# A change to a kernel

A Trainium2 kernel in raw Bass. Each change is traced through the code before it is run; then its result is given, and at the end why.

## The inputs

From the reference program:

~~~python
D_MODEL = 1024
BATCH = 1
SEQ = 1024
DEPTH = 1
DEC_BATCH = 8
DEC_SEQ = 1
PAST_LEN = 1024
PAGE_SIZE = 128
CHUNK = 128
A_GROUPS = 8
A_GROUP_DIM = 64
A_WIDTH = A_GROUPS * A_GROUP_DIM
HEAD_DIM = 64
HEADS_PER_GROUP = 4
DILATION_GROUPS = ((128, 1), (512, 4), (2048, 16))
N_DGROUPS = len(DILATION_GROUPS)
B_QK_WIDTH = N_DGROUPS * HEADS_PER_GROUP * HEAD_DIM
B_OUT_WIDTH = HEADS_PER_GROUP * HEAD_DIM
ROPE_THETA = 10000.0
IN_SPLITS = (A_WIDTH, 2 * A_WIDTH, 2 * A_WIDTH + B_QK_WIDTH, 2 * A_WIDTH + 2 * B_QK_WIDTH,
             2 * A_WIDTH + 3 * B_QK_WIDTH, 2 * A_WIDTH + 3 * B_QK_WIDTH + D_MODEL)
IN_WIDTH = 2 * A_WIDTH + 3 * B_QK_WIDTH + 2 * D_MODEL
N_EXPERT_GROUPS = 4
EXPERTS_PER_GROUP = 8
N_EXPERTS = N_EXPERT_GROUPS * EXPERTS_PER_GROUP
TOP_K = 2
D_EXPERT = 512
MOE_BLOCK = 128
EPS = 1e-6
kernel_name = 'gated_gmlp_dilated_swa_hiermoe_step'
~~~

The reference program's inputs, by name, type and shape:

~~~text
x_prompt: float32 [1, 1024, 1024]
x_sample: float32 [8, 1, 1024]
cache_kv_g0: float32 [1, 8, 128, 2, 4, 64]
cache_kv_g1: float32 [1, 8, 512, 2, 4, 64]
cache_kv_g2: float32 [1, 8, 1024, 2, 4, 64]
norm1_g: float32 [1, 1024]
w_in: float32 [1, 1024, 5376]
b_in: float32 [1, 5376]
a_ln_g: float32 [1, 512]
a_ln_b: float32 [1, 512]
w_spatial: float32 [1, 8, 128, 128]
b_spatial: float32 [1, 8, 128]
w_a_proj: float32 [1, 512, 1024]
w_b_proj: float32 [1, 256, 1024]
w_o: float32 [1, 1024, 1024]
norm2_g: float32 [1, 1024]
w_group_router: float32 [1, 1024, 4]
b_group_router: float32 [1, 4]
w_expert_router: float32 [1, 1024, 32]
b_expert_router: float32 [1, 32]
w_gate: float32 [1, 32, 1024, 512]
w_up: float32 [1, 32, 1024, 512]
w_down: float32 [1, 32, 512, 1024]
final_norm_g: float32 [1024]
~~~

## The kernel

This version passes the check below. Parts that the changes do not touch are left out, as marked.

~~~python
from contextlib import ExitStack, contextmanager
import numpy as np
import concourse.bass as bass
from concourse import mybir
from concourse.alu_op_type import AluOpType as ALU
ACT = mybir.ActivationFunctionType
F32 = mybir.dt.float32
F32R = mybir.dt.float32r
I32 = mybir.dt.int32
X = mybir.AxisListType.X
P = 128
D = 1024
KD = D // P
SEQ = 1024
NS = 8
TOK = SEQ + NS
NT = SEQ // P
TILES = NT + 1
# ... lines 19 to 29 left out
EPS = 1e-6
NEG = -1.0e30
NE = 32
NEG_GROUPS = 4
# ... lines 34 to 40 stand in the diff
COL_GA = 2 * AW + 3 * NG * HW
COL_GB = COL_GA + D
ZW = COL_GB + D
CHUNKS = []
# ... lines 45 to 54 left out
NTC = TOK // TC
# ... lines 56 to 79 left out
def perm_rows(ap, g, t, keep=SEQ):
    if g == 0:
        return ap[t * P - (SEQ - keep):(t + 1) * P - (SEQ - keep)]
    if g == 1:
        first = (t % 2) * P - (SEQ - keep) // 4
# ... lines 85 to 88 left out
def build(nc, a, out):
    ctx = ExitStack()
    with ctx:
# ... lines 92 to 95 left out
        def sem_b(name):
            return ctx.enter_context(nc.semaphore(name))
        def scratch(name, shape, dt=F32):
            return nc.dram_tensor(name, shape, dt, kind="Internal").ap()
        att_d = scratch("att_records", (NG, TOK, AR))
        new_d = scratch("sample_qkv", (NG * 3, NS, HW))
        stat_d = scratch("sample_stats", (NG, 2, NS * H))
# ... lines 103 to 109 stand in the diff
        class Region:
            def __init__(self, at, end=top):
                self.at, self.end = at, end
            def __call__(self, name, shape, dt=F32):
                size = int(np.prod(shape[1:])) * 4
                t = nc.alloc_sbuf_tensor_at(name, shape, dt, offset=self.at)
                self.at += (size + 31) // 32 * 32
                assert self.at <= self.end, (name, self.at, self.end)
                return t
        keep = Region(base)
        ident = keep("ident", [P, P])
# ... lines 121 to 127 stand in the diff
        mv = keep("va_moments", [P, TILES, 2])
        ss = keep("square_sums", [P, TILES])
        rstd = keep("rstd", [P, TILES])
        hh_at = keep.at
        r0 = Region(hh_at)
        hh = r0("h_T_hi", [P, KD, TOK], F32R)
        hl = r0("h_T_lo", [P, KD, TOK], F32R)
        raw_at = r0.at
        raw = r0("w_raw", [P, 2, KD, CW])
        wh = r0("w_hi", [P, 2, KD, CW], F32R)
        wl = r0("w_lo", [P, 2, KD, CW], F32R)
        r1_at = r0.at
# ... lines 140 to 142 left out
        def chain_of(eng, s):
            n = [0]
            def link(ins):
                n[0] += 1
                ins.then_inc(s, 1)
                eng.wait_ge(s, n[0])
# ... lines 149 to 239 left out
        def wait_evicted(eng, i):
            if i in DPOS:
                eng.wait_ge(s_z, DPOS[i] + 1)
            else:
                eng.wait_ge(s_fm, i - len(EVICT_DVE) + 1)
# ... lines 245 to 248 left out
        with nc.Block() as block:
            @block.sync
            def _(sp):
# ... lines 252 to 266 left out
                sp.dma_start(g1row[:], a["norm1_g"][0].partition_broadcast(P)).then_inc(s_const, 16)
# ... lines 268 to 353 left out
            def _(act):
                def h_hi(t):
                    r = rows(t)
                    act.wait_ge(s_hT, t + 1)
                    for half in range(2):
                        src = bank(3 + 2 * (t % 2) + half).rearrange("p (k q) -> p k q", k=4)[:, :, 0:r]
                        nc.scalar.copy(hh[:, 4 * half:4 * half + 4, t * P:t * P + r], src).then_inc(s_hh, 1)
# ... lines 361 to 363 left out
                nc.scalar.copy(bcol[:], bank(0)[:, 0:ZW // P]).then_inc(s_bcol, 1)
                def split_hi(c):
                    act.wait_ge(s_w[c % 2], 16 * (c // 2 + 1))
                    if c >= 2:
                        act.wait_ge(s_pj, FIRST_STEP[c - 1])
                    nc.scalar.activation(wh[:, c % 2].rearrange("p k n -> p (k n)"),
                                         raw[:, c % 2].rearrange("p k n -> p (k n)"),
                                         ACT.Copy).then_inc(s_wh, 1)
# ... lines 372 to 381 left out
                for i in range(NSTEP + 3):
# ... lines 383 to 402 left out
                    if i >= 1 and i - 1 in AT_STEP:
                        b = AT_STEP[i - 1]
                        act.wait_ge(s_pT, b + 1)
                        nc.scalar.copy(probT[:, 0:H, :].rearrange("p a q -> p (a q)"), bank(5)).then_inc(s_pTa, 1)
# ... lines 407 to 422 left out
            def _(dve):
# ... lines 424 to 427 left out
                def split_lo(c):
                    dve.wait_ge(s_wh, c + 1)
                    nc.vector.tensor_tensor(wl[:, c % 2].rearrange("p k n -> p (k n)"),
                                            raw[:, c % 2].rearrange("p k n -> p (k n)"),
                                            wh[:, c % 2].rearrange("p k n -> p (k n)").bitcast(F32),
                                            ALU.subtract).then_inc(s_wl, 1)
                def h_lo(t):
                    r = rows(t)
                    for half in range(2):
                        dve.wait_ge(s_hh, 2 * t + half + 1)
                        src = bank(3 + 2 * (t % 2) + half).rearrange("p (k q) -> p k q", k=4)[:, :, 0:r]
# ... lines 439 to 459 left out
                for i in range(NSTEP + 3):
# ... lines 461 to 464 left out
                    if i in DPOS:
# ... lines 466 to 488 left out
                        nc.vector.tensor_tensor(dst, bank(i % 2)[0:r, 0:CW], brow[0:r, c % 2, :],
                                                ALU.add).then_inc(s_z, 1)
# ... lines 491 to 502 left out
                    if i in AT_STEP:
# ... lines 504 to 514 left out
                        for pair in range(2):
                            src = bank(3 + pair).rearrange("p (h k) -> p h k", h=2)[:, :, k0:2 * P]
                            nc.vector.scalar_tensor_tensor(
                                prob[:, pair:H:2, k0:2 * P], src, SCALE,
                                m.to_broadcast([P, 2, 2 * P - k0]), ALU.mult, ALU.add).then_inc(s_sb, 1)
# ... lines 520 to 665 left out
        with nc.Block() as block:
            @block.sync
            def _(sp):
                sp.dma_start(wsp[:], a["w_spatial"][0].rearrange("g t s -> t g s")).then_inc(s_mc, 16)
                sp.dma_start(causal[:], a["c_causal_T"]).then_inc(s_mc, 16)
                sp.dma_start(lng[:], a["a_ln_g"][0].partition_broadcast(P)).then_inc(s_mc, 16)
                sp.dma_start(lnb[:], a["a_ln_b"][0].partition_broadcast(P)).then_inc(s_mc, 16)
                bs = a["b_spatial"][0].rearrange("(m two) t -> two m t", two=2)
                for two in range(2):
                    sp.dma_start(bsb[64 * two:64 * two + 64], bs[two].partition_broadcast(64)).then_inc(s_mc, 16)
                with nc.allow_non_contiguous_dma(reason="eight single elements each"):
                    sp.dma_start(w00[:], a["w_spatial"][0, :, 0, 0:1].rearrange("g o -> o g")[0]
                                 .partition_broadcast(NS)).then_inc(s_mc, 16)
                    sp.dma_start(b00[:], a["b_spatial"][0, :, 0:1].rearrange("g o -> o g")[0]
                                 .partition_broadcast(NS)).then_inc(s_mc, 16)
# ... lines 681 to 687 left out
            def _(pool):
                pool.wait_ge(s_mc, 16 * 8)
                for t in range(TILES):
# ... lines 691 to 694 left out
                    pool.tensor_tensor(va[0:r, t, :], va[0:r, t, :], lnb[0:r, :], ALU.add).then_inc(s_vn, 1)
# ... lines 696 to 708 left out
            def _(dve):
# ... lines 710 to 727 left out
                for t in range(TILES):
# ... lines 729 to 732 left out
                    if t == NT:
# ... lines 734 to 738 left out
                        nc.vector.tensor_tensor(v8, v8, b00[:].unsqueeze(2).to_broadcast([NS, 8, 64]),
                                                ALU.add).then_inc(s_smix, 1)
# ... lines 741 to 814 left out
        with nc.Block() as block:
            @block.sync
            def _(sp):
                caches = [a[f"cache_kv_g{g}"][0].rearrange("b (s d) two h e -> s b d (two h e)", d=d)[:, :, 0, :]
                          for g, d in enumerate(DIL)]
                def load_group(g):
# ... lines 821 to 823 left out
                    sp.dma_start(qb[:].rearrange("p b c -> p (b c)"),
                                 new_d[3 * g].rearrange("b c -> (b c)").partition_broadcast(P)).then_inc(s_qb, 16)
# ... lines 826 to 882 left out
            def _(dve):
                link = chain_of(dve, s_cd)
                def group_scores(g):
# ... lines 886 to 891 left out
                    nc.vector.tensor_reduce(ssc[0:nk, :],
                                            kc[0:nk, :, 0:HW].rearrange("p b (h e) -> p b h e", h=H),
                                            X, ALU.add).then_inc(s_ss, 1)
                def group_max(g):
# ... lines 896 to 900 left out
                    nc.vector.tensor_reduce(sst[:, g, 0:1], prs[:, 0:nk], X, ALU.max, negate=True).then_inc(s_snm, 1)
# ... lines 902 to 905 left out
                def combine(t):
# ... lines 907 to 946 left out
                    else:
                        link(red)
                        vs = new[:].rearrange("p (g w) c -> p g w c", g=NG)
                        for g in range(NG):
# ... lines 951 to 953 left out
                            add = nc.vector.tensor_tensor(ocm[0:NS, :], ocm[0:NS, :], vs[:, g, 2, :], ALU.add)
                            if g < NG - 1:
                                link(add)
                        add.then_inc(s_oc, 1)
# ... lines 958 to 1019 left out
        with nc.Block() as block:
            @block.sync
            def _(sp):
# ... lines 1023 to 1028 left out
                def store_merged(i, n):
                    sp.wait_ge(s_mg, (2 * i + n + 1) * NTC)
                    row = (2 * i + n) * P
                    sp.dma_start(mt_d[row:row + P, :], mrg[:, n, :]).then_inc(s_mo[n], 16)
# ... lines 1033 to 1049 left out
            def _(act):
                def unit_hi(u):
# ... lines 1052 to 1054 left out
                    nc.scalar.copy(abh[:, u % 2, 0:proj_k(u)], abr[:, 0:proj_k(u)]).then_inc(s_abh, 1)
# ... lines 1056 to 1070 left out
            def _(dve):
# ... lines 1072 to 1077 left out
                for s, (u, n, j) in enumerate(GS):
# ... lines 1079 to 1091 left out
                    else:
# ... lines 1093 to 1097 left out
                        nc.vector.tensor_tensor(dst, dst, prd[:, nm % 2], ALU.add).then_inc(s_mg, 1)
# ... lines 1099 to 1123 left out
        rw = Region(hh_at, raw_at)
        woh = rw("w_o_hi", [P, KD, D], F32R)
        wol = rw("w_o_lo", [P, KD, D], F32R)
        r5 = Region(r1_at)
        mtr = r5("merged_raw", [P, 2, KD, P])
        mth = r5("merged_hi", [P, 2, KD, P], F32R)
        mtl = r5("merged_lo", [P, 2, KD, P], F32R)
        xo = r5("x_rows", [P, 2, D])
        x2 = r5("x_mixed", [P, 2, D])
        h2 = r5("moe_rows", [P, 2, D])
        h2T = r5("moe_T", [P, 2, KD, P])
        jk5 = r5("square_junk2", [P, D])
# ... lines 1136 to 1142 stand in the diff
        s_wol = sem_b("w_o_lo_ready")
        s_mi = [sem_b(f"merged_in{i}") for i in range(2)]
        s_xi = [sem_b(f"x_rows_in{i}") for i in range(2)]
        s_mth = sem_b("merged_hi_ready")
# ... lines 1147 to 1159 left out
        with nc.Block() as block:
            @block.sync
            def _(sp):
                wo_v = a["w_o"][0].rearrange("(k p) n -> p k n", p=P)
                def load_wo(c):
                    if c >= 2:
                        sp.wait_ge(s_wol, c - 1)
# ... lines 1167 to 1181 left out
                sp.dma_start(g2row[:], a["norm2_g"][0].partition_broadcast(P)).then_inc(s_rc, 16)
                sp.dma_start(wr[:, :, 0:4], a["w_group_router"][0].rearrange("(k p) n -> p k n", p=P)).then_inc(s_rc, 16)
                sp.dma_start(wr[:, :, 4:36], a["w_expert_router"][0].rearrange("(k p) n -> p k n", p=P)) \
                    .then_inc(s_rc, 16)
                sp.dma_start(brr[:, 0:4], a["b_group_router"][0].partition_broadcast(P)).then_inc(s_rc, 16)
                sp.dma_start(brr[:, 4:36], a["b_expert_router"][0].partition_broadcast(P)).then_inc(s_rc, 16)
# ... lines 1188 to 1197 stand in the diff
                    sp.dma_start(h2_d[t * P:t * P + r], h2[0:r, t % 2, :]).then_inc(s_h2o[t % 2], 16)
                for i in range(2):
                    sp.wait_ge(s_x2o[i], 16 * len(range(i, TILES, 2)))
                    sp.wait_ge(s_h2o[i], 16 * len(range(i, TILES, 2)))
                sp.wait_ge(s_tab, 16)
            @block.scalar
            def _(act):
                def tile_hi(t):
# ... lines 1206 to 1209 left out
                    nc.scalar.copy(mth[:, t % 2, :, 0:r], mtr[:, t % 2, :, 0:r]).then_inc(s_mth, 1)
                def wo_hi(c):
                    act.wait_ge(s_wo[c % 2], 16 * (c // 2 + 1))
                    nc.scalar.copy(woh[:, :, c * CW:(c + 1) * CW], raw[:, c % 2]).then_inc(s_woh, 1)
# ... lines 1214 to 1236 left out
            def _(dve):
# ... lines 1238 to 1243 left out
                def wo_lo(c):
                    dve.wait_ge(s_woh, c + 1)
                    nc.vector.tensor_tensor(wol[:, :, c * CW:(c + 1) * CW], raw[:, c % 2],
                                            woh[:, :, c * CW:(c + 1) * CW].bitcast(F32),
                                            ALU.subtract).then_inc(s_wol, 1)
# ... lines 1249 to 1253 left out
                for t in range(TILES + 2):
                    if t + 1 < TILES:
                        tile_lo(t + 1)
                    if t < TILES:
# ... lines 1258 to 1262 left out
                        for half in range(2):
                            cols = slice(512 * half, 512 * half + 512)
                            nc.vector.tensor_tensor(x2[0:r, t % 2, cols], bank(2 * (t % 2) + half)[0:r, :],
                                                    xo[0:r, t % 2, cols], ALU.add).then_inc(s_x2, 1)
                        dve.wait_ge(s_x2, 2 * (t + 1))
                        nc.vector.tensor_tensor_reduce(jk5[0:r, :], x2[0:r, t % 2, :], x2[0:r, t % 2, :], 1.0, 0.0,
                                                       ALU.mult, ALU.add, ss[0:r, t:t + 1]).then_inc(s_sq5, 1)
# ... lines 1270 to 1278 left out
                    if t >= 2:
                        r = rows(t - 2)
                        dve.wait_ge(s_rt, t - 1)
                        nc.vector.tensor_tensor(logits[0:r, t - 2, :], bank(6)[0:r, 0:36], brr[0:r, :],
                                                ALU.add).then_inc(s_lg, 1)
            @block.tensor
            def _(pe):
# ... lines 1286 to 1296 left out
                for t in range(TILES + 2):
                    if t < TILES:
# ... lines 1299 to 1302 left out
                        for half in range(2):
                            cols = slice(512 * half, 512 * half + 512)
                            if t == 0:
                                pe.wait_ge(s_wol, 2 * half + 2)
                            for k in range(KD):
                                for i, (x_, w_) in enumerate(((mth, woh), (mth, wol), (mtl, woh))):
                                    m = nc.tensor.matmul(bank(2 * (t % 2) + half)[0:r, :], x_[:, t % 2, k, 0:r],
                                                         w_[:, k, cols], start=(k == 0 and i == 0),
                                                         stop=(k == KD - 1 and i == 2))
# ... lines 1312 to 1314 left out
                    if 1 <= t <= TILES:
                        r = rows(t - 1)
                        pe.wait_ge(s_h2, t)
                        if t >= 2:
                            pe.wait_ge(s_h2c, 2 * (t - 1))
                        for k in range(KD):
# ... lines 1321 to 1348 stand in the diff
        pg = r6("group_prob", [P, TILES])
        em = r6("expert_logits", [P, TILES, NE])
        tmp = r6("weighted_match", [P, TILES, NE])
        oh1 = r6("first_onehot", [P, TILES, NE])
        oh2 = r6("second_onehot", [P, TILES, NE])
        v12 = r6("top_values", [P, 2, TILES])
        wmx = r6("match_max", [P, TILES])
        msk = r6("chosen", [P, TILES, NE])
        pre = r6("earlier_in_tile", [P, TILES, NE])
        tbs = r6("earlier_tiles", [P, TILES + 1, NE])
        cmp9 = r6("block_compare", [P, NE, TILES])
        nb32 = r6("expert_blocks", [P, NE])
# ... lines 1361 to 1371 stand in the diff
        s_vd = sem_b("value_diff_ready")
        s_vx = sem_b("value_exp_ready")
        s_mk = sem_b("chosen_ready")
        s_cn = sem_b("counts_ready")
# ... lines 1376 to 1382 stand in the diff
        s_tb = sem_b("slot_table_in")
        s_ix = sem_b("block_tokens_copied")
        s_ox = sem_b("block_out_rows_copied")
# ... lines 1386 to 1391 left out
        s_hT7 = sem_b("hidden_transposed")
        s_th = sem_b("hidden_T_hi_ready")
        s_tl = sem_b("hidden_T_lo_ready")
# ... lines 1395 to 1410 stand in the diff
            body(1)
            with eng.Fori(2, NBMAX) as b:
                with eng.If(b < n):
                    body(b)
        def later(b, d):
            return not isinstance(b, int) or b >= d
# ... lines 1417 to 1450 stand in the diff
                pool.wait_ge(s_fc, 16 * 5)
                for t in range(TILES):
                    r = rows(t)
# ... lines 1454 to 1466 stand in the diff
                        pool.wait_ge(s_xg, 16 * b)
                    nc.gpsimd.tensor_copy(idx[:], tab[:, bass.ds(2 * b, 1)]).then_inc(s_ix, 1)
                    pool.reg_mov(count, b + 1)
                    pool.wait_ge(s_ix, 1)
                    pool.wait_ge(s_ix, count)
                    if later(b, 1):
                        pool.wait_ge(s_xT, b)
                    pool.indirect_dma_start(xg[:], None, h2_d[:, :],
                                            bass.IndirectOffsetOnAxis(ap=idx[:], axis=0),
                                            bounds_check=TOK - 1, oob_is_err=False).then_inc(s_xg, 16)
                def scatter(b):
                    if later(b, 1):
                        pool.wait_ge(s_yo, 16 * b)
                    nc.gpsimd.tensor_copy(odx[:], tab[:, bass.ds(2 * b + 1, 1)]).then_inc(s_ox, 1)
# ... lines 1481 to 1486 left out
                    pool.indirect_dma_start(ys_d[:, :], bass.IndirectOffsetOnAxis(ap=odx[:], axis=0),
                                            yb[:], None, bounds_check=2 * TOK - 1,
                                            oob_is_err=False).then_inc(s_yo, 16)
                def body(b):
                    gather(b)
                    if later(b, 2):
                        scatter(b - 2)
                over_blocks(pool, body, n)
                scatter(last2)
                scatter(last2 + 1)
                pool.wait_ge(s_yo, 16 * last2 + 32)
            @block.scalar
            def _(act):
                act.wait_ge(s_ge, 1)
# ... lines 1501 to 1517 stand in the diff
                        act.wait_ge(s_hd, b)
                    nc.scalar.activation(sil[:], bank(0), ACT.Silu).then_inc(s_si, 1)
                def rows_hi(b):
                    act.wait_ge(s_xT, b + 1)
                    for half in range(2):
                        nc.scalar.copy(xTh[:, 4 * half:4 * half + 4].rearrange("p k q -> p (k q)"),
                                       bank(2 + half)).then_inc(s_xh, 1)
                def hidden_hi(b):
                    act.wait_ge(s_hT7, b + 1)
                    nc.scalar.copy(hTh[:].rearrange("p k q -> p (k q)"), bank(4)).then_inc(s_th, 1)
                def out_rows(b):
                    act.wait_ge(s_um[2], 2 * b + 2)
                    if later(b, 1):
                        act.wait_ge(s_yo, 16 * b)
# ... lines 1532 to 1546 stand in the diff
                out_rows(last2)
                hidden_hi(last2 + 1)
                split_hi(2, last2 + 1)
                out_rows(last2 + 1)
            @block.vector
            def _(dve):
                link = chain_of(dve, s_c6)
                V = nc.vector
                dve.wait_ge(s_fc, 16 * 5)
                gl, el = logits[:, :, 0:4], logits[:, :, 4:36]
                B = [P, TILES, NE]
                def col(x, n=NE):
                    return x.unsqueeze(2).to_broadcast([P, TILES, n])
                def first_match(out_, val, mx, ramp0, n):
                    rp = ramp[:, ramp0:ramp0 + n].unsqueeze(1).to_broadcast([P, TILES, n])
# ... lines 1562 to 1564 left out
                    link(V.tensor_reduce(wmx[:], w, X, ALU.max))
# ... lines 1566 to 1575 left out
                link(V.scalar_tensor_tensor(em[:], oh1[:], NEG, em[:], ALU.mult, ALU.add))
                link(V.tensor_reduce(v12[:, 1], em[:], X, ALU.max))
                first_match(oh2[:], em[:], v12[:, 1], R32, NE)
                V.tensor_tensor(v12[:, 1], v12[:, 1], v12[:, 0], ALU.subtract).then_inc(s_vd, 1)
                link(V.tensor_tensor(msk[:], oh1[:], oh2[:], ALU.add))
                V.tensor_tensor(msk[:], msk[:], col(valid[:]), ALU.mult).then_inc(s_mk, 1)
                dve.wait_ge(s_gx, 1)
                link(V.tensor_reduce(pg[:], ge[:], X, ALU.add))
                link(V.reciprocal(pg[:], pg[:]))
                dve.wait_ge(s_vx, 1)
                link(V.tensor_scalar(wmx[:], v12[:, 1], 1.0, None, ALU.add))
# ... lines 1587 to 1590 left out
                link(V.tensor_copy(pre[:].rearrange("p t e -> p (t e)"), bank(0)[:, 0:TILES * NE]))
                tot = bank(1)[:, 0:TILES * NE].rearrange("p (t e) -> p t e", t=TILES)
                link(V.memset(tbs[:, 0, :], 0.0))
                for t in range(TILES):
                    link(V.tensor_tensor(tbs[:, t + 1, :], tbs[:, t, :], tot[:, t, :], ALU.add))
# ... lines 1596 to 1601 stand in the diff
                    link(V.tensor_copy(scn[:, 1 - cur, 0:step], scn[:, cur, 0:step]))
                    link(V.tensor_tensor(scn[:, 1 - cur, step:NE], scn[:, cur, step:NE], scn[:, cur, 0:NE - step],
                                         ALU.add))
                    cur, step = 1 - cur, 2 * step
                ends = scn[:, cur, :]
# ... lines 1607 to 1648 stand in the diff
                    if later(b, 1):
                        dve.wait_ge(s_hT7, b)
                    nc.vector.tensor_tensor(hid[:], bank(1), sil[:], ALU.mult).then_inc(s_hd, 1)
                def rows_lo(b):
                    for half in range(2):
                        dve.wait_ge(s_xh, 2 * b + half + 1)
                        nc.vector.tensor_tensor(
                            xTl[:, 4 * half:4 * half + 4].rearrange("p k q -> p (k q)"), bank(2 + half),
                            xTh[:, 4 * half:4 * half + 4].rearrange("p k q -> p (k q)").bitcast(F32),
                            ALU.subtract).then_inc(s_xl, 1)
                def hidden_lo(b):
                    dve.wait_ge(s_th, b + 1)
                    nc.vector.tensor_tensor(hTl[:].rearrange("p k q -> p (k q)"), bank(4),
# ... lines 1662 to 1674 stand in the diff
                hidden_lo(last2 + 1)
                split_lo(2, last2 + 1)
            @block.tensor
            def _(pe):
                pe.wait_ge(s_mk, 1)
                pe.wait_ge(s_fc, 16 * 5)
                mv_ = msk[:].rearrange("p t e -> p (t e)")
# ... lines 1682 to 1689 stand in the diff
                        pe.wait_ge(s_xl, 2 * b)
                    for k in range(KD):
                        m = nc.tensor.transpose(bank(2 + k // 4)[:, (k % 4) * P:(k % 4 + 1) * P],
# ... lines 1693 to 1703 stand in the diff
                            cols = slice(512 * k, 512 * k + 512)
                            h_, l_ = weh[:, 2 * m_ + u, cols], wel[:, 2 * m_ + u, cols]
                            xh, xl = xTh[:, 4 * u + k], xTl[:, 4 * u + k]
                            for i, (x_, w_) in enumerate(((xh, h_), (xh, l_), (xl, h_))):
                                m = nc.tensor.matmul(bank(m_), x_, w_, start=(u == 0 and k == 0 and i == 0),
                                                     stop=(u == 1 and k == 3 and i == 2))
                        m.then_inc(s_um[m_], 1)
                def hidden_T(b):
                    pe.wait_ge(s_hd, b + 1)
                    if later(b, 1):
                        pe.wait_ge(s_tl, b)
                    for k in range(4):
# ... lines 1716 to 1727 stand in the diff
                                h_, l_ = weh[:, 4 + u, cols], wel[:, 4 + u, cols]
                                xh, xl = hTh[:, 2 * u + k], hTl[:, 2 * u + k]
                                for i, (x_, w_) in enumerate(((xh, h_), (xh, l_), (xl, h_))):
# ... lines 1731 to 1734 left out
                def body(b):
                    rows_T(b)
                    if later(b, 2):
                        down(b - 2)
                    if later(b, 1):
                        hidden_T(b - 1)
                    gate_up(0, b)
                    gate_up(1, b)
                over_blocks(pe, body, n)
                down(last2)
                hidden_T(last2 + 1)
                down(last2 + 1)
# ... lines 1747 to 1765 left out
        with nc.Block() as block:
            @block.sync
            def _(sp):
                sp.dma_start(gfr[:], a["final_norm_g"].partition_broadcast(P)).then_inc(s_gf, 16)
                def load_rows(t):
# ... lines 1771 to 1775 left out
                    sp.dma_start(y2[0:r, t % 3, :], ys_d[TOK + t * P:TOK + t * P + r]).then_inc(s_y2[t % 3], 16)
# ... lines 1777 to 1794 left out
            def _(dve):
                dve.wait_ge(s_gf, 16)
                for t in range(TILES + 1):
                    if t < TILES:
# ... lines 1799 to 1801 left out
                        nc.vector.scalar_tensor_tensor(y1[0:r, t % 3, :], y1[0:r, t % 3, :], gate2[0:r, t, 0:1],
                                                       xf[0:r, t % 3, :], ALU.mult, ALU.add).then_inc(s_f1, 1)
                        dve.wait_ge(s_f1, t + 1)
                        nc.vector.scalar_tensor_tensor(y1[0:r, t % 3, :], y2[0:r, t % 3, :], gate2[0:r, t, 1:2],
                                                       y1[0:r, t % 3, :], ALU.mult, ALU.add).then_inc(s_f2, 1)
# ... lines 1807 to 1809 left out
                        nc.vector.tensor_tensor_reduce(jk8[0:r, :], y1[0:r, t % 3, :], y1[0:r, t % 3, :], 1.0, 0.0,
                                                       ALU.mult, ALU.add, ss[0:r, t:t + 1]).then_inc(s_ms8, 1)
# ... lines 1812 to 1827 left out
def _constants():
    f = np.float32
    c = {"c_ident": np.eye(P, dtype=f)}
    q, k = np.arange(P)[:, None], np.arange(P)[None, :]
    band = np.concatenate([k >= q, k <= q], axis=1)
    c["c_mask"] = np.where(band, f(0), f(NEG)).astype(f)
    c["c_mask2"] = np.where(((q - k) % 2 == 0) & (k <= q), f(0), f(NEG)).astype(f)
    inv = (f(1.0) / (f(10000.0) ** (np.arange(DH // 2, dtype=f) * f(2.0 / DH)))).astype(f)
    table = np.zeros((NG, TILES, P, 2 * DH), f)
    tokens = np.arange(SEQ)
    for g, d in enumerate((1, 4, NT)):
        order = tokens.reshape(SEQ // d, d).T.reshape(-1)
        pos = np.concatenate([order, np.full(P, PAST)]).astype(f)
        ang = (pos[:, None] * inv[None]).astype(f).astype(np.float64)
        cos, sin = np.cos(ang).astype(f), np.sin(ang).astype(f)
        table[g] = np.concatenate([cos, cos, -sin, sin], axis=1).reshape(TILES, P, 2 * DH)
    c["c_rope"] = table
    c["c_before"] = (q < k).astype(f)
# ... lines 1846 to 1856 stand in the diff
    from concourse.bass_utils import run_bass_kernel_spmd as _run
    nc = _bacc.Bacc("TRN2", target_bir_lowering=False, num_devices=1)
    arrays, a = {}, {}
    for name, v in [(n, np.ascontiguousarray(inputs[n])) for n in _INS] + list(_constants().items()):
# ... lines 1861 to 1867 left out
~~~

## The check

Each version is built for the chip and then run in the instruction-level simulator with its race detector on. The run must end, and the outputs must be finite and agree with the reference within bounds. A version can fail by a data race, a semaphore race, a deadlock, NaN or inf, wrong values, a read of memory that it has not written, or a refusal by the build. The simulator fills memory that was never written with NaN and refuses most reads of bytes that still belong to an earlier tile. The race detector takes semaphore waits and drains, with what follows from them, as order. Queue order serves between TensorE's matmuls and transposes, except in the row-tile case below; on another engine it does not order a compute instruction's write after an earlier compute instruction's read, whatever the distance. It also counts as data races, when nothing orders them, two engines on one PSUM bank and 32-partition quadrant, reads included; two matmuls from different row tiles of one tiling mode into one bank and quadrant; and two Pool instructions in which different Q7 cores both read or both write the same 16 partitions, the cores being counted from each operand's start partition. A wait on an engine's compute instruction covers its earlier compute instructions. Most reads of SBUF or PSUM bytes last written under another tensor's name are refused, padding included.

## Change 1, to the kernel above

~~~diff
--- before.py
+++ after.py
@@ -34,7 +34,7 @@
 PER_GROUP = 8
 DE = 512
 BLK = 128
-NBMAX = (2 * TOK + NE * (BLK - 1)) // BLK
+NBMAX = NE + 2 * TOK // BLK
 CW = 256
 AR = HW + 2 * H
 COL_U, COL_VA, COL_Q, COL_K, COL_V = 0, AW, 2 * AW, 2 * AW + NG * HW, 2 * AW + 2 * NG * HW
@@ -103,7 +103,7 @@
         mt_d = scratch("merged_T", (D, TOK))
         x2_d = scratch("x_after_mix", (TOK, D))
         h2_d = scratch("moe_input", (TOK, D))
-        tab_d = scratch("slot_assignment", ((NBMAX + 1) * BLK, 2), I32)
+        tab_d = scratch("slot_assignment", (NBMAX * BLK, 2), I32)
         ys_d = scratch("expert_rows", (2 * TOK, D))
         base = (nc.sbuf_base + 63) // 64 * 64
         top = nc.sbuf_usable_end
@@ -121,7 +121,7 @@
         logits = keep("logits", [P, TILES, 36])
         dest = keep("assignment_slot", [P, TILES, 2], I32)
         gate2 = keep("gate2", [P, TILES, 2])
-        blk = keep("block_table", [1, 4, NBMAX + 1], I32)
+        blk = keep("block_table", [1, 2, NBMAX], I32)
         nblk = keep("n_blocks", [1, 2], I32)
         bcol = keep("bias_columns", [P, ZW // P])
         eps = keep("epsilon", [P, 1])
@@ -1136,7 +1136,28 @@
         g2row = r5("norm2_row", [P, D])
         wr = r5("w_router", [P, KD, 36])
         brr = r5("b_router_row", [P, 36])
-        z5 = r5("no_tokens", [P, 2 * (NBMAX + 1)], I32)
+        z5 = r5("no_tokens", [P, 2 * NBMAX], I32)
+        UN = 6
+        wraw = nc.alloc_sbuf_tensor_at("expert_raw", [P, UN, 2048], F32, offset=raw_at)
+        assert r1_at == raw_at + UN * 2048 * 4
+        rc_at = (top - 2048) // 64 * 64
+        assert r5.at <= rc_at
+        rc = Region(rc_at)
+        cbef = rc("before", [P, P])
+        cone = rc("ones", [P, P])
+        ramp = rc("ramps", [P, 4 + NE + NBMAX + TILES])
+        valid = rc("valid", [P, TILES])
+        ctok = rc("assignments", [P, TILES, 2, 2], I32)
+        s_fc = sem_b("routing_consts_in")
+        s_ui = [sem_b(f"expert_half_in{u}") for u in range(UN)]
+        SLOT = [2, 3, 4, 5, 0, 1]
+        gate_v = a["w_gate"][0].rearrange("e (u k p) n -> e u p k n", u=2, p=P)
+        up_v = a["w_up"][0].rearrange("e (u k p) n -> e u p k n", u=2, p=P)
+        down_v = a["w_down"][0].rearrange("e (u k p) n -> e u p k n", u=2, p=P)
+        def load_half(sp, u, e):
+            src = (gate_v, up_v, down_v)[u // 2]
+            sp.dma_start(wraw[:, SLOT[u]].rearrange("p (k n) -> p k n", k=(2 if u >= 4 else 4)),
+                         src[bass.ds(e, 1), u % 2].rearrange("o p k n -> (o p) k n")).then_inc(s_ui[u], 16)
         s_rc = sem_b("router_consts_in")
         s_wo = [sem_b(f"w_o_chunk_in{i}") for i in range(2)]
         s_woh = sem_b("w_o_hi_ready")
@@ -1188,10 +1209,19 @@
                 sp.dma_start(z5[:], a["c_none"]).then_inc(s_rc, 16)
                 sp.wait_ge(s_rc, 16 * 6)
                 sp.dma_start(tab_d.rearrange("(p c) o -> p (c o)", p=P), z5[:]).then_inc(s_tab, 16)
+                sp.dma_start(cbef[:], a["c_before"]).then_inc(s_fc, 16)
+                sp.dma_start(cone[:], a["c_ones"]).then_inc(s_fc, 16)
+                sp.dma_start(ramp[:], a["c_ramp"].partition_broadcast(P)).then_inc(s_fc, 16)
+                sp.dma_start(valid[:], a["c_valid"]).then_inc(s_fc, 16)
+                sp.dma_start(ctok[:].rearrange("p t k c -> p (t k c)"), a["c_token"].rearrange("p t k c -> p (t k c)")).then_inc(s_fc, 16)
                 for t in range(TILES):
                     r = rows(t)
                     if t + 2 < TILES:
                         load_tile(t + 2)
+                    if t < UN:
+                        if t == 4:
+                            sp.wait_ge(s_wol, 4)
+                        load_half(sp, t, 0)
                     sp.wait_ge(s_x2, 2 * (t + 1))
                     sp.dma_start(x2_d[t * P:t * P + r], x2[0:r, t % 2, :]).then_inc(s_x2o[t % 2], 16)
                     sp.wait_ge(s_h2, t + 1)
@@ -1321,28 +1351,22 @@
                             m = nc.tensor.transpose(bank(4 + k // 4)[:, (k % 4) * P:(k % 4) * P + r],
                                                     h2[0:r, (t - 1) % 2, k * P:(k + 1) * P], ident[0:r, 0:r])
                         m.then_inc(s_h2T, 1)
-        r7 = Region(hh_at)
-        UN = 6
-        wraw = r7("expert_raw", [P, UN, 2048])
-        weh = r7("expert_hi", [P, UN, 2048], F32R)
+        ra = Region(hh_at, raw_at)
+        weh = ra("expert_hi", [P, UN, 2048], F32R)
+        xTh = ra("block_T_hi", [P, KD, P], F32R)
+        xTl = ra("block_T_lo", [P, KD, P], F32R)
+        sil = ra("silu_gate", [P, DE])
+        hid = ra("hidden", [P, DE])
+        hTh = ra("hidden_T_hi", [P, 4, P], F32R)
+        hTl = ra("hidden_T_lo", [P, 4, P], F32R)
+        r7 = Region(r1_at, rc_at)
         wel = r7("expert_lo", [P, UN, 2048], F32R)
+        xg = r7("block_rows", [P, D])
+        yb = r7("block_out", [P, D])
         idx = r7("block_tokens", [P, 1], I32)
         odx = r7("block_out_rows", [P, 1], I32)
         tab = r7("slot_table", [P, 2 * NBMAX], I32)
-        xg = r7("block_rows", [P, D])
-        xTh = r7("block_T_hi", [P, KD, P], F32R)
-        xTl = r7("block_T_lo", [P, KD, P], F32R)
-        sil = r7("silu_gate", [P, DE])
-        hid = r7("hidden", [P, DE])
-        hTh = r7("hidden_T_hi", [P, 4, P], F32R)
-        hTl = r7("hidden_T_lo", [P, 4, P], F32R)
-        yb = r7("block_out", [P, D])
-        r6 = Region(r7.at)
-        cbef = r6("before", [P, P])
-        cone = r6("ones", [P, P])
-        ramp = r6("ramps", [P, 4 + NE + NBMAX + 1 + TILES])
-        valid = r6("valid", [P, TILES])
-        ctok = r6("assignments", [P, TILES, 2, 2], I32)
+        r6 = Region(r7.at, rc_at)
         gmx = r6("group_max", [P, TILES])
         ge = r6("group_exp", [P, TILES, 4])
         oh4 = r6("group_onehot", [P, TILES, 4])
@@ -1361,11 +1385,9 @@
         scn = r6("scan", [P, 2, NE])
         slot = r6("slot", [P, TILES, NE])
         dsf = r6("dest_float", [P, 2, TILES])
-        cmpb = r6("owner_compare", [1, NBMAX + 1, NE])
-        btf = r6("block_table_float", [1, 4, NBMAX + 1])
-        bsc = r6("load_scan", [1, 2, NBMAX + 1])
-        R4, R32, RB, R128 = 0, 4, 4 + NE, 4 + NE + NBMAX + 1
-        s_fc = sem_b("routing_consts_in")
+        cmpb = r6("owner_compare", [1, NBMAX, NE])
+        btf = r6("block_table_float", [1, 2, NBMAX])
+        R4, R32, RB, R128 = 0, 4, 4 + NE, 4 + NE + NBMAX
         s_c6 = sem_b("vector_chain_routing")
         s_ge = sem_b("group_diff_ready")
         s_gx = sem_b("group_exp_ready")
@@ -1376,7 +1398,6 @@
         s_ds = sem_b("dest_ready")
         s_bt = sem_b("block_table_ready")
         s_st = sem_b("slots_scattered")
-        s_ui = [sem_b(f"expert_half_in{u}") for u in range(UN)]
         s_uh = [sem_b(f"{n}_hi_ready") for n in ("gate", "up", "down")]
         s_ul = [sem_b(f"{n}_lo_ready") for n in ("gate", "up", "down")]
         s_um = [sem_b(f"{n}_multiplied") for n in ("gate", "up", "down")]
@@ -1395,16 +1416,16 @@
         s_xz = sem_b("block_rows_cleared")
         s_y = sem_b("block_out_ready")
         s_yo = sem_b("block_out_stored")
-        def block_value(eng, row, b, top_):
-            if isinstance(b, int) and b == 0 and row in (1, 2, 3):
-                return (None, 0, 0, 1)[row]
-            return eng.value_load(blk[0:1, row, bass.ds(b, 1)], min_val=0, max_val=top_)
+        def expert_of(eng, b):
+            if isinstance(b, int) and b == 0:
+                return 0
+            return eng.value_load(blk[0:1, 0, bass.ds(b, 1)], min_val=0, max_val=NE - 1)
         @contextmanager
         def if_fresh(eng, b):
             if isinstance(b, int) and b == 0:
                 yield
             else:
-                with eng.If(block_value(eng, 3, b, 1) > 0):
+                with eng.If(eng.value_load(blk[0:1, 1, bass.ds(b, 1)], min_val=0, max_val=1) > 0):
                     yield
         def over_blocks(eng, body, n):
             body(0)
@@ -1417,34 +1438,18 @@
         with nc.Block() as block:
             @block.sync
             def _(sp):
-                sp.dma_start(cbef[:], a["c_before"]).then_inc(s_fc, 16)
-                sp.dma_start(cone[:], a["c_ones"]).then_inc(s_fc, 16)
-                sp.dma_start(ramp[:], a["c_ramp"].partition_broadcast(P)).then_inc(s_fc, 16)
-                sp.dma_start(valid[:], a["c_valid"]).then_inc(s_fc, 16)
-                sp.dma_start(ctok[:].rearrange("p t k c -> p (t k c)"), a["c_token"].rearrange("p t k c -> p (t k c)")).then_inc(s_fc, 16)
-                sp.wait_ge(s_bt, 1)
-                n = sp.value_load(nblk[0:1, 0:1], min_val=2 * TOK // BLK, max_val=NBMAX)
-                last2 = sp.value_load(nblk[0:1, 1:2], min_val=2 * TOK // BLK - 2, max_val=NBMAX - 2)
-                gate_v = a["w_gate"][0].rearrange("e (u k p) n -> e u p k n", u=2, p=P)
-                up_v = a["w_up"][0].rearrange("e (u k p) n -> e u p k n", u=2, p=P)
-                down_v = a["w_down"][0].rearrange("e (u k p) n -> e u p k n", u=2, p=P)
-                def load(b, halves):
-                    with if_fresh(sp, b):
-                        e = block_value(sp, 0, b, NE - 1)
-                        before = block_value(sp, 2, b, NE - 1)
-                        for u in halves:
-                            if later(b, 1):
-                                sp.wait_ge(s_ul[u // 2], 2 * before + 1 + u % 2)
-                            src = (gate_v, up_v, down_v)[u // 2]
-                            sp.dma_start(wraw[:, u].rearrange("p (k n) -> p k n", k=(2 if u >= 4 else 4)),
-                                         src[bass.ds(e, 1), u % 2].rearrange("o p k n -> (o p) k n")) \
-                                .then_inc(s_ui[u], 16)
-                def body(b):
-                    load(b, range(4))
-                    if later(b, 1):
-                        load(b - 1, range(4, UN))
-                over_blocks(sp, body, n)
-                load(last2 + 1, range(4, UN))
+                def load(e, halves):
+                    for u in halves:
+                        sp.wait_ge(s_ul[u // 2], 2 * e - 1 + u % 2)
+                        load_half(sp, u, e)
+                load(1, range(4))
+                sp.wait_ge(s_st, 16 * 2 * TILES)
+                sp.dma_start(tab[:].rearrange("p (b o) -> p b o", o=2), tab_d.rearrange("(b p) o -> p b o", p=P)) \
+                    .then_inc(s_tb, 16)
+                with sp.Fori(2, NE) as e:
+                    load(e, range(4))
+                    load(e - 1, range(4, UN))
+                load(NE - 1, range(4, UN))
             @block.gpsimd
             def _(pool):
                 pool.wait_ge(s_ds, 1)
@@ -1454,13 +1459,11 @@
                     for k in range(2):
                         pool.indirect_dma_start(tab_d[:, :], bass.IndirectOffsetOnAxis(ap=dest[0:r, t, k:k + 1], axis=0),
                                                 ctok[0:r, t, k, :], None).then_inc(s_st, 16)
-                pool.wait_ge(s_st, 16 * 2 * TILES)
-                pool.dma_start(tab[:].rearrange("p (b o) -> p b o", o=2), tab_d[0:NBMAX * BLK].rearrange("(b p) o -> p b o", p=P)).then_inc(s_tb, 16)
                 pool.memset(xg[:], 0.0).then_inc(s_xz, 1)
                 pool.wait_ge(s_xz, 1)
                 pool.wait_ge(s_tb, 16)
-                n = pool.value_load(nblk[0:1, 0:1], min_val=2 * TOK // BLK, max_val=NBMAX)
-                last2 = pool.value_load(nblk[0:1, 1:2], min_val=2 * TOK // BLK - 2, max_val=NBMAX - 2)
+                n = pool.value_load(nblk[0:1, 0:1], min_val=NE, max_val=NBMAX)
+                last2 = pool.value_load(nblk[0:1, 1:2], min_val=NE - 2, max_val=NBMAX - 2)
                 count = pool.alloc_register("awaited_count")
                 def gather(b):
                     if later(b, 1):
@@ -1501,17 +1504,19 @@
                 nc.scalar.activation(ge[:], ge[:], ACT.Exp).then_inc(s_gx, 1)
                 act.wait_ge(s_vd, 1)
                 nc.scalar.activation(v12[:, 1], v12[:, 1], ACT.Exp).then_inc(s_vx, 1)
-                act.wait_ge(s_bt, 1)
-                n = act.value_load(nblk[0:1, 0:1], min_val=2 * TOK // BLK, max_val=NBMAX)
-                last2 = act.value_load(nblk[0:1, 1:2], min_val=2 * TOK // BLK - 2, max_val=NBMAX - 2)
                 def split_hi(m, b):
                     with if_fresh(act, b):
-                        load = block_value(act, 1, b, NE - 1)
+                        e = expert_of(act, b)
                         for u in (2 * m, 2 * m + 1):
-                            act.wait_ge(s_ui[u], 16 * load + 16)
+                            act.wait_ge(s_ui[u], 16 * e + 16)
                             if later(b, 1):
                                 act.wait_ge(s_um[m], 2 * b - 1 + u % 2)
-                            nc.scalar.copy(weh[:, u], wraw[:, u]).then_inc(s_uh[m], 1)
+                            nc.scalar.copy(weh[:, u], wraw[:, SLOT[u]]).then_inc(s_uh[m], 1)
+                for m in range(3):
+                    split_hi(m, 0)
+                act.wait_ge(s_bt, 1)
+                n = act.value_load(nblk[0:1, 0:1], min_val=NE, max_val=NBMAX)
+                last2 = act.value_load(nblk[0:1, 1:2], min_val=NE - 2, max_val=NBMAX - 2)
                 def silu(b):
                     act.wait_ge(s_um[0], 2 * b + 2)
                     if later(b, 1):
@@ -1532,15 +1537,17 @@
                     for half in range(2):
                         nc.scalar.copy(yb[:, 512 * half:512 * half + 512], bank(5 + half)).then_inc(s_y, 1)
                 def body(b):
-                    split_hi(0, b)
                     if later(b, 1):
+                        split_hi(0, b)
                         silu(b - 1)
                     rows_hi(b)
-                    split_hi(1, b)
+                    if later(b, 1):
+                        split_hi(1, b)
                     if later(b, 2):
                         out_rows(b - 2)
                     if later(b, 1):
                         hidden_hi(b - 1)
+                    if later(b, 2):
                         split_hi(2, b - 1)
                 over_blocks(act, body, n)
                 silu(last2 + 1)
@@ -1596,6 +1603,7 @@
                 link(V.tensor_tensor(cmp9[:], tbs[:, TILES, :].unsqueeze(2).to_broadcast([P, NE, TILES]),
                                      ramp[:, R128:R128 + TILES].unsqueeze(1).to_broadcast([P, NE, TILES]), ALU.is_gt))
                 link(V.tensor_reduce(nb32[:], cmp9[:], X, ALU.add))
+                link(V.tensor_scalar(nb32[:], nb32[:], 1.0, None, ALU.max))
                 link(V.tensor_copy(scn[:, 0], nb32[:]))
                 cur, step = 0, 1
                 while step < NE:
@@ -1607,42 +1615,34 @@
                 first = scn[:, 1 - cur, :]
                 link(V.tensor_tensor(first, ends, nb32[:], ALU.subtract))
                 link(V.tensor_scalar(first, first, float(BLK), None, ALU.mult))
-                link(V.tensor_tensor(cmpb[:], ramp[0:1, RB:RB + NBMAX + 1].unsqueeze(2)
-                                     .to_broadcast([1, NBMAX + 1, NE]),
-                                     ends[0:1].unsqueeze(1).to_broadcast([1, NBMAX + 1, NE]), ALU.is_ge))
-                owner, load, before, fresh = (btf[:, n, :] for n in range(4))
-                link(V.tensor_reduce(owner, cmpb[:], X, ALU.add))
-                link(V.tensor_scalar(owner, owner, float(NE - 1), None, ALU.min))
-                link(V.memset(fresh[:, 0:1], 1.0))
-                link(V.tensor_tensor(fresh[:, 1:], owner[:, 1:], owner[:, 0:NBMAX], ALU.not_equal))
-                link(V.tensor_copy(bsc[:, 0], fresh))
-                cur2, step = 0, 1
-                while step < NBMAX + 1:
-                    link(V.tensor_copy(bsc[:, 1 - cur2, 0:step], bsc[:, cur2, 0:step]))
-                    link(V.tensor_tensor(bsc[:, 1 - cur2, step:], bsc[:, cur2, step:],
-                                         bsc[:, cur2, 0:NBMAX + 1 - step], ALU.add))
-                    cur2, step = 1 - cur2, 2 * step
-                link(V.tensor_scalar(load, bsc[:, cur2], -1.0, None, ALU.add))
-                link(V.tensor_scalar(before, load, -1.0, 0.0, ALU.add, ALU.max))
-                link(V.tensor_copy(nblk[:, 0:1], ends[0:1, NE - 1:NE]))
-                link(V.tensor_scalar(nblk[:, 1:2], ends[0:1, NE - 1:NE], -2.0, None, ALU.add))
-                V.tensor_copy(blk[:], btf[:]).then_inc(s_bt, 1)
                 link(V.tensor_tensor(slot[:], pre[:], tbs[:, 0:TILES, :], ALU.add))
                 link(V.tensor_tensor(slot[:], slot[:], first.unsqueeze(1).to_broadcast(B), ALU.add))
                 for k, oh in enumerate((oh1, oh2)):
                     link(V.tensor_tensor(tmp[:], oh[:], slot[:], ALU.mult))
                     link(V.tensor_reduce(dsf[:, k], tmp[:], X, ALU.add))
                 V.tensor_copy(dest[:].rearrange("p t k -> p k t"), dsf[:]).then_inc(s_ds, 1)
-                dve.wait_ge(s_bt, 1)
-                n = dve.value_load(nblk[0:1, 0:1], min_val=2 * TOK // BLK, max_val=NBMAX)
-                last2 = dve.value_load(nblk[0:1, 1:2], min_val=2 * TOK // BLK - 2, max_val=NBMAX - 2)
                 def split_lo(m, b):
                     with if_fresh(dve, b):
-                        load = block_value(dve, 1, b, NE - 1)
+                        e = expert_of(dve, b)
                         for u in (2 * m, 2 * m + 1):
-                            dve.wait_ge(s_uh[m], 2 * load + 1 + u % 2)
-                            nc.vector.tensor_tensor(wel[:, u], wraw[:, u], weh[:, u].bitcast(F32),
+                            dve.wait_ge(s_uh[m], 2 * e + 1 + u % 2)
+                            nc.vector.tensor_tensor(wel[:, u], wraw[:, SLOT[u]], weh[:, u].bitcast(F32),
                                                     ALU.subtract).then_inc(s_ul[m], 1)
+                for m in range(3):
+                    split_lo(m, 0)
+                link(V.tensor_tensor(cmpb[:], ramp[0:1, RB:RB + NBMAX].unsqueeze(2).to_broadcast([1, NBMAX, NE]),
+                                     ends[0:1].unsqueeze(1).to_broadcast([1, NBMAX, NE]), ALU.is_ge))
+                owner, fresh = btf[:, 0, :], btf[:, 1, :]
+                link(V.tensor_reduce(owner, cmpb[:], X, ALU.add))
+                link(V.tensor_scalar(owner, owner, float(NE - 1), None, ALU.min))
+                link(V.memset(fresh[:, 0:1], 1.0))
+                link(V.tensor_tensor(fresh[:, 1:], owner[:, 1:], owner[:, 0:NBMAX - 1], ALU.not_equal))
+                link(V.tensor_copy(nblk[:, 0:1], ends[0:1, NE - 1:NE]))
+                link(V.tensor_scalar(nblk[:, 1:2], ends[0:1, NE - 1:NE], -2.0, None, ALU.add))
+                V.tensor_copy(blk[:], btf[:]).then_inc(s_bt, 1)
+                dve.wait_ge(s_bt, 1)
+                n = dve.value_load(nblk[0:1, 0:1], min_val=NE, max_val=NBMAX)
+                last2 = dve.value_load(nblk[0:1, 1:2], min_val=NE - 2, max_val=NBMAX - 2)
                 def hidden(b):
                     dve.wait_ge(s_si, b + 1)
                     dve.wait_ge(s_um[1], 2 * b + 2)
@@ -1662,13 +1662,14 @@
                                             hTh[:].rearrange("p k q -> p (k q)").bitcast(F32),
                                             ALU.subtract).then_inc(s_tl, 1)
                 def body(b):
-                    split_lo(0, b)
                     if later(b, 1):
+                        split_lo(0, b)
                         hidden(b - 1)
                     rows_lo(b)
-                    split_lo(1, b)
                     if later(b, 1):
+                        split_lo(1, b)
                         hidden_lo(b - 1)
+                    if later(b, 2):
                         split_lo(2, b - 1)
                 over_blocks(dve, body, n)
                 hidden(last2 + 1)
@@ -1682,8 +1683,8 @@
                 nc.tensor.matmul(bank(0)[:, 0:TILES * NE], cbef[:], mv_, start=True, stop=True)
                 nc.tensor.matmul(bank(1)[:, 0:TILES * NE], cone[:], mv_, start=True, stop=True).then_inc(s_cn, 1)
                 pe.wait_ge(s_bt, 1)
-                n = pe.value_load(nblk[0:1, 0:1], min_val=2 * TOK // BLK, max_val=NBMAX)
-                last2 = pe.value_load(nblk[0:1, 1:2], min_val=2 * TOK // BLK - 2, max_val=NBMAX - 2)
+                n = pe.value_load(nblk[0:1, 0:1], min_val=NE, max_val=NBMAX)
+                last2 = pe.value_load(nblk[0:1, 1:2], min_val=NE - 2, max_val=NBMAX - 2)
                 def rows_T(b):
                     pe.wait_ge(s_xg, 16 * b + 16)
                     if later(b, 1):
@@ -1693,11 +1694,11 @@
                                                 xg[:, k * P:(k + 1) * P], ident[:])
                     m.then_inc(s_xT, 1)
                 def gate_up(m_, b):
-                    load = block_value(pe, 1, b, NE - 1)
+                    e = expert_of(pe, b)
                     if later(b, 1):
                         pe.wait_ge((s_si, s_hd)[m_], b)
                     for u in range(2):
-                        pe.wait_ge(s_ul[m_], 2 * load + 1 + u)
+                        pe.wait_ge(s_ul[m_], 2 * e + 1 + u)
                         if m_ == 0:
                             pe.wait_ge(s_xl, 2 * b + 1 + u)
                         for k in range(4):
@@ -1716,12 +1717,12 @@
                         m = nc.tensor.transpose(bank(4)[:, k * P:(k + 1) * P], hid[:, k * P:(k + 1) * P], ident[:])
                     m.then_inc(s_hT7, 1)
                 def down(b):
-                    load = block_value(pe, 1, b, NE - 1)
+                    e = expert_of(pe, b)
                     pe.wait_ge(s_tl, b + 1)
                     if later(b, 1):
                         pe.wait_ge(s_y, 2 * b)
                     for u in range(2):
-                        pe.wait_ge(s_ul[2], 2 * load + 1 + u)
+                        pe.wait_ge(s_ul[2], 2 * e + 1 + u)
                         for k in range(2):
                             for half in range(2):
                                 cols = slice(1024 * k + 512 * half, 1024 * k + 512 * half + 512)
@@ -1846,11 +1847,11 @@
     c["c_ones"] = np.ones((P, P), f)
     c["c_causal_T"] = (q <= k).astype(f)
     c["c_ramp"] = np.concatenate([NEG_GROUPS - np.arange(NEG_GROUPS), NE - np.arange(NE),
-                                  np.arange(NBMAX + 1), BLK * np.arange(TILES)]).astype(f)
+                                  np.arange(NBMAX), BLK * np.arange(TILES)]).astype(f)
     token = np.arange(TILES)[None] * P + np.arange(P)[:, None]
     c["c_valid"] = (token < TOK).astype(f)
     c["c_token"] = np.stack([np.stack([token, token + k * TOK], -1) for k in range(2)], 2).astype(np.int32)
-    c["c_none"] = np.full((P, 2 * (NBMAX + 1)), 1 << 20, np.int32)
+    c["c_none"] = np.full((P, 2 * NBMAX), 1 << 20, np.int32)
     return c
 def kernel(**inputs):
     import concourse.bacc as _bacc
~~~

### Trace

1. The diff in order.
- NBMAX becomes `NE + 2 * TOK // BLK` = 48 (it was 47). `tab_d`, `blk`, `z5`, `ramp`, `cmpb`, `btf` and the two constants follow it. `blk` keeps two rows.
- `wraw` moves to `raw_at`. Routing constants move to `rc_at`. `s_fc`, `s_ui`, `SLOT` and `load_half` are defined before the mixing block.
- The mixing block's SP queue gains the constant loads and the six half-loads of expert 0.
- `weh`, `xTh` to `hTl` move to `hh_at`; `wel`, `xg`, `yb`, `idx`, `odx`, `tab` to `r1_at`.
- `block_value` becomes `expert_of`, and `if_fresh` reads row 1.
- SP's expert loop becomes a static walk over experts and also loads `tab`. Pool loses its `s_st` wait and `tab` DMA.
- ACT and DVE split expert 0 before the block loop. DVE clamps `nb32` to at least 1, and the block-table code moves after `s_ds`.
- PE waits on `2 * e + 1 + u`.

2. Does NBMAX cover the clamped count? An expert with c ≥ 1 rows takes 1 + floor((c-1)/128) blocks, and an empty one takes 1. The sum is at most 32 + 2064//128 = 48, and at least 32, which agrees with `min_val=NE`. `tab_d` has 48*128 rows, which viewed as 128 partitions is 96 words each, equal to `z5` [P, 96]. The ramp has 4+32+48+9 = 93 entries on both sides, and R128 = 84. Shapes agree.

3. Space. hh plus hl is 2*8*1032*4 = 66048 bytes; `weh` to `hTl` is 49152+4096+4096+4*2048 = 65536, so it fits before `raw_at`. `raw`, `wh`, `wl` are 16384 each, 49152 in all, which is 6*2048*4, so the assert on `r1_at` holds. `r7` takes 49152+8192+64+384 = 57792, and `r6` about 18112. With 2880 of `keep`, the end lies near base + 193984, and 2048 are reserved at the top. The Trainium skill's SBUF page gives about 208 KiB usable per partition, so some 17 KB remain. `r5` takes 67232 from `r1_at`, well below `rc_at`.

4. Can the early expert loads overwrite live bytes? Halves u = 0..3 go to slots 2..5, the old `wh` and `wl` bytes, which the mixing block's printed lines do not use: `wo_hi` and `wo_lo` read `raw` only. Halves 4 and 5 go to slots 0 and 1, the `raw` bytes, after `sp.wait_ge(s_wol, 4)`. Four chunks of 256 columns make `s_wol` 4, and each `wo_lo` waited on `s_woh`, so ACT's reads are covered too. At t = 4 SP has already waited `s_x2` ≥ 8, which PE's `pe.wait_ge(s_wol, 2 * half + 2)` puts behind `s_wol` 4, so that wait cannot hang.

5. Are the early constants waited for? Five DMAs raise `s_fc` to 80; DVE, PE and Pool each keep `wait_ge(s_fc, 16 * 5)`. ACT waits `s_ui[u]` ≥ 16 before its first copy from `wraw`. Nothing in `r5` reaches `rc_at`.

6. Expert walk. e = 1, u = 0: wait `s_ul[0]` ≥ 1; u = 1: ≥ 2; both come from `split_lo(0, 0)`. e = 2, u = 0: ≥ 3, expert 1's gate half 0. e = 31, u = 5: `s_ul[2]` ≥ 62, expert 30's second down half. Each DMA thus follows DVE's read of its slot, and DVE's read followed ACT's. ACT waits `s_ui[u]` ≥ 16e+16, which is the (e+1)th load. Since every expert now has a block, fresh blocks and experts run one to one; `2 * e + 1 + u` counts correctly.

7. Does the walk deadlock? `load(2, range(4))` needs expert 1's gate and up splits, made in the body of its first block; then `load(1, range(4, 6))` needs only expert 0's down split, made before the loop. The next body's `split_hi(2, b-1)` then finds its data. `body(1)` skips the down split, correctly, as `split_hi(2, 0)` has run. The last `load(NE - 1, range(4, UN))` pairs with `split_hi(2, last2 + 1)`, or with an earlier fresh block of expert 31. The walk ends.

8. The `tab` DMA on SP: `sp.wait_ge(s_st, 16 * 2 * TILES)` precedes it, 288 for 18 scatters, and Pool waits `s_tb` ≥ 16 before reading. It has 128*48 short runs, 384 per engine, far below the 65,535 limit. The earlier clear of `tab_d` was awaited by `s_tab`.

9. Block table on DVE: `owner` [1, 48]; `fresh[:, 1:]` has 47 entries against `owner[:, 0:47]`; `fresh[:, 0:1]` is memset. Both rows of `btf` are written before `blk` is copied. `ends` still holds, since only the other half of `scn` was overwritten by `first`.

10. Moved reads of `nblk`: who orders each reader? Writers are `link(V.tensor_copy(nblk[:, 0:1], ...))` and the `tensor_scalar` for `nblk[:, 1:2]`, followed by the `s_bt` increment. ACT, DVE and PE each run `wait_ge(s_bt, 1)` before `value_load`. SP no longer reads it. Pool reads it with `n = pool.value_load(nblk[0:1, 0:1], ...)`, and the lines before it wait on `s_ds`, `s_fc`, `s_xz` and `s_tb` (and the unprinted part holds no line there: the diff hunks and printed lines are contiguous from `pool.wait_ge(s_ds, 1)` onwards).

11. Was Pool ordered before? The old DVE code raised `s_bt` before the `dest` copy that raises `s_ds`, so `pool.wait_ge(s_ds, 1)` covered the `nblk` writes. Now the `dest` copy comes first, then six `split_lo` instructions, then `cmpb`, `owner`, `fresh`, and only then `nblk`. The `s_ds` wait covers none of these.

12. Could `s_tb` supply the order? It comes from SP's DMA, which follows `s_ul[0]` ≥ 2, `s_ul[1]` ≥ 2 and `s_st`. Those `s_ul` values come from `split_lo(0, 0)` and `split_lo(1, 0)`, earlier than `split_lo(2, 0)` and the `nblk` writes. `s_st` comes from Pool's own scatters, after `s_ds`. `s_xz` is Pool's memset. No chain reaches an instruction at or after the `nblk` writes. The Trainium skill's overview of the architecture says the engines run in parallel and synchronise only through semaphores, so DVE's write and Pool's read of `nblk` are unordered.

13. What would Pool see? Eighteen indirect scatters and the DMA round trips take tens of microseconds, on the order of DVE's six splits of 2048 fp32 elements and the table arithmetic. Pool may well read the finished value, which leaves the race rather than the values as the visible fault. If Pool ran first it would read words never written under `nblk`.

14. Weighing. Layout, expert counts and waits for weights hold. The one fault is Pool's unguarded `value_load` of `nblk`, present on every schedule as an unordered pair. The forecast is a data race on `nblk`; a read of unwritten bytes is the lesser possibility, if Pool comes first.

Verdict before the run: it fails with a data race (chance of passing: 8 in 100).

### Result

The version failed with a data race.

~~~text
RaceCondition: Single-core race (core 0)
READ(n_blocks_54) without proper synchronization with prior op WRITE(n_blocks_54) which is DVE instruction #678, but this READ is only synchronized with DVE instructions through #670.
Prior Instruction I-10511 : DVE TensorCopy wait:S[vector_chain_routing]>=63 out=[dt.int32@n_blocks_54_set:[[2, 1], [1, 1]]] in=[dt.float32@scan_9738_set+63:[[64, 1], [1, 1]]]  update:S[vector_chain_routing]++1
Current Instruction I-9867 :  PL TensorLoad wait:S[slot_table_in]>=16 out=[R[Pool_tmp_load_n_blocks_54_9866]] in=[dt.int32@n_blocks_54_set:[[2, 1], [1, 1]]] 
~~~

## Trying a fix

Steps 10 to 12 found it: #678 is DVE's `nblk[:, 0:1]` copy, the TensorLoad is Pool's `value_load`, and `slot_table_in` (`s_tb`) carries DVE's order only to #670, `split_lo(1, 0)`'s second subtraction. Pool needs `s_bt`, which also covers `nblk[:, 1:2]` for `last2`.

~~~diff
--- before.py
+++ after.py
@@ -1463,4 +1463,5 @@
                 pool.wait_ge(s_xz, 1)
                 pool.wait_ge(s_tb, 16)
+                pool.wait_ge(s_bt, 1)
                 n = pool.value_load(nblk[0:1, 0:1], min_val=NE, max_val=NBMAX)
                 last2 = pool.value_load(nblk[0:1, 1:2], min_val=NE - 2, max_val=NBMAX - 2)
~~~

`s_bt` rises after both `nblk` writes, so both Pool loads become ordered. The wait closes no cycle: DVE reaches `s_bt` through ACT's splits of expert 0, whose halves were loaded in the mixing block, and neither needs a Pool gather. SP, ACT, DVE and PE have no such gap in the printed lines. The remaining risk is a fault in the block loop that this race hid. Chance of passing: 90 in 100.

The patched version passed the check.

The run confirms that the order on `nblk` was all the check still missed; the patched version was not run on a chip. The patch cures the fault. It gives up only Pool's freedom to begin `body(0)`, whose gather needs no `n`, before the block table is complete. The wait could equally stand before `pool.wait_ge(s_tb, 16)`, since both waits precede the loads.

## Why change 1 failed

The rule comes from the check: a wait on an engine's compute instruction covers that engine's earlier compute instructions, and none after it. Before the change the `nblk` writes preceded the `dest` copy that raises `s_ds`, so `pool.wait_ge(s_ds, 1)` covered them.

A chip would be exposed as well. The Trainium skill's architecture page says engines run in parallel and synchronise only through semaphores, so Pool could read whatever the bytes of `nblk` held before DVE's writes and run the wrong number of blocks (not run).

The trace in hindsight. Steps 10 to 12 decided it and hold: the `s_ds` wait no longer covers the `nblk` writes, and `s_tb` reaches only to the up splits. Recounted and confirmed: 48 blocks, 93 ramp entries, 57792 and 18112 bytes, 288 for the scatters, 62 for the last wait.

Step 4 speaks only for printed lines of the mixing block. Step 13's "tens of microseconds" is a guess that no run shows. The patched version, with one added wait, settles for the check the layout and expert-walk doubts of steps 3 to 9.

To carry over. When a change moves an engine's compute writes past the instruction whose semaphore used to cover them, list every engine that reads those bytes and follow each reader's waits to a compute instruction of the writing engine at or after the last write; a reader whose waits lead, directly or through other engines, to no such instruction, and which no drain orders either, like Pool here, has lost its order although its own lines still look guarded.
